# A change to a kernel

A Trainium2 kernel in raw Bass. Each change is traced through the code before it is run; then its result is given, and at the end why.

## The inputs

From the reference program:

~~~python
D_MODEL = 1024
BATCH = 1
SEQ = 1024
DEPTH = 2
GRID_W = 64
CTX_LEN = 256
W_CONV = D_MODEL
W_LRU = D_MODEL
W_EVEN = W_CONV + W_LRU
N_LRU_HEADS = 8
LRU_HEAD_DIM = W_LRU // N_LRU_HEADS
CONV_WIDTH = 31
CONV_PAD = (15, 15)
SHORT_CONV_WIDTH = 4
SHORT_CONV_PAD = (2, 1)
LRU_C = 8.0
W_POOL = 2 * D_MODEL
POOL_WINDOWS = (2, 4, 8, 16)
N_POOL_GROUPS = len(POOL_WINDOWS)
POOL_GROUP_DIM = W_POOL // N_POOL_GROUPS
N_EVEN = (DEPTH + 1) // 2
N_ODD = DEPTH // 2
RMS_EPS = 1e-6
LN_EPS = 1e-5
PLE_DIM = 256
N_MIXERS = 2
EPS = 1e-6
GLA_HEADS = 4
GLA_KEY_DIM = D_MODEL // 2
GLA_VAL_DIM = D_MODEL
GLA_DK = GLA_KEY_DIM // GLA_HEADS
GLA_DV = GLA_VAL_DIM // GLA_HEADS
GLA_GATE_RANK = 16
GLA_GATE_NORMALIZER = 16.0
GLA_CHUNK = 64
GLA_IN = 2 * GLA_KEY_DIM + 2 * GLA_VAL_DIM + GLA_GATE_RANK
FOX_HEADS = 16
FOX_WIDTH = D_MODEL
FOX_HD = FOX_WIDTH // FOX_HEADS
FOX_BLOCK = 128
FOX_IN = 4 * FOX_WIDTH + FOX_HEADS
N_GLA = (DEPTH + 1) // 2
N_FOX = DEPTH // 2
def setup_inputs(seed=0):
    out = dict(first_inputs(seed))
    for name, value in second_inputs(seed + 1).items():
        if name != "x":
            out[name + "_2"] = value
    return out
def setup_inputs(seed=0):
    import zlib
    import numpy as np
    out = dict(_drawn_inputs(seed))
    spreads = {}
    factors = {'ev_conv_b': 8.0,
     'ev_ln_g': 5.155,
     'ev_ln_b': 8.0,
     'ev_b_r': 8.0,
     'ev_b_i': 8.0,
     'od_scale': 2.907,
     'norm_mixer_2': 2.912,
     'gla_o_norm_2': 5.949,
     'fox_q_norm_2': 8.0,
     'fox_k_norm_2': 8.0,
     'ple_norm_2': 8.0,
     'final_norm_2': 2.715}
    for name, (base, spread) in spreads.items():
        noise = np.random.default_rng([zlib.crc32(name.encode()), seed]).standard_normal(out[name].shape)
        drawn = base * np.exp(spread * noise) if base else spread * noise
        out[name] = __import__('jax').numpy.asarray(drawn.astype(out[name].dtype))
    for name, factor in factors.items():
        out[name] = (out[name] * factor).astype(out[name].dtype)
    return out
~~~

## The kernel

This version passes the check below. Parts that the changes do not touch are left out, as marked.

~~~python
import numpy as np
import concourse.bass as bass
from concourse import mybir
F32, F32R, BF16 = mybir.dt.float32, mybir.dt.float32r, mybir.dt.bfloat16
ALU, ACT, AX = mybir.AluOpType, mybir.ActivationFunctionType, mybir.AxisListType
P = 128
D = 1024
T = 1024
C = 256
KT = D // P
TC = T + C
HALF = 512
# ... lines 13 to 54 left out
class Line:
# ... lines 56 to 66 left out
    def repeat(self, times, steps, body):
        start = self.base + self.k
        with self.eng.Fori(0, times) as i:
            self.base, self.k = start + i * steps, 0
            body(i)
            assert self.k == steps, (self.k, steps)
        self.base, self.k = start + times * steps, 0
def build(nc, dram, out):
# ... lines 75 to 80 left out
    def S(name):
        if name not in sems:
            sems[name] = nc.alloc_semaphore(name)
        return sems[name]
# ... lines 85 to 147 left out
    ps = nc.alloc_psum_tensor("ps", [P, 8, HALF], F32)
# ... lines 149 to 153 left out
    def bank(b, lo=0, hi=HALF):
# ... lines 155 to 250 left out
    STEPS_AT = {}
    for j, halves in enumerate((range(0, 5), range(5, 10), range(11, 18), range(18, 24))):
        STEPS_AT |= {h: (j, ks) for h, ks in spread(list(range(8)), list(halves)).items()}
    STEPS_AT |= {5: (1, [0, 1]), 6: (1, [2]), 7: (1, [3, 4]), 8: (1, [5]), 9: (1, [6, 7])}
    STEPS_LAST = {h: x for h, x in STEPS_AT.items() if h < 11}
    STEPS_LAST |= {h: (2, ks) for h, ks in spread(list(range(8)), list(range(11, 22))).items()}
# ... lines 257 to 274 left out
    def low_part(p, i, hh):
        if isinstance(p, int) and p == 7:
# ... lines 277 to 306 left out
    def _(sp):
# ... lines 308 to 329 left out
        def at_least(sem, v):
            if not isinstance(v, int) or v > 0:
                sp.wait_ge(S(sem), v)
                sp.sem_inc(S("begun"), 1)
# ... lines 334 to 351 left out
        def load_tile(name, i, j, at, w, widths, before=0):
            sp.wait_ge(S("w_split"), first[name] + before + j + i * len(widths) + 1)
            if name == "w_fox_in":
                sp.sem_inc(S("begun"), 1)
# ... lines 356 to 358 left out
        def fox_pair(i, widths):
            for j, w in enumerate(widths):
                if j == 3 and not (isinstance(i, int) and i == 0):
# ... lines 362 to 364 left out
            if isinstance(i, int) and i == 0:
# ... lines 366 to 369 left out
            if not (isinstance(i, int) and i == 0):
# ... lines 371 to 418 left out
    def _(pool):
# ... lines 420 to 427 left out
        def split_tile(name, i, j, w, widths, before):
            n = first[name] + before + j + i * len(widths)
            b = wbuf(name, j)
            if name == "w_gla_in" and j == 4:
                pool.wait_ge(S("g_att"), i + 1)
                for q in range(2):
                    pool.sem_inc(S("begun"), 1)
# ... lines 435 to 442 left out
            pool.sem_inc(S("begun"), 1)
# ... lines 444 to 498 left out
    def _(pe):
# ... lines 500 to 509 left out
        def project(s, dst, hi, lo, kts=8, off=0, kt0=0, ready=None, chunks=None, start=True, stop=True,
                    ks=None):
            for k in ks or range(kts):
# ... lines 513 to 515 left out
                for c0, cn, o in chunks or [(0, HALF, dst[:, 0:HALF]), (HALF, HALF, dst[:, HALF:2 * HALF])]:
                    src = o[1:] if isinstance(o, tuple) else (hi, lo)
                    o = o[0] if isinstance(o, tuple) else o
# ... lines 519 to 569 left out
        def two_tiles(name, after, tiles, evacuated, takes):
            steps = [(0, q, k) for q in range(2) for k in range(KT)]
            for k in range(KT + 4):
                steps += [(1, 0, k)] if k < KT else []
                steps += [(1, 1, k - 4)] if k >= 4 else []
            for c, q, k in steps:
# ... lines 576 to 761 left out
                        pe.wait_ge(S(ring), 2 * i + q + 1)
                    take(nm, i, j)
                    project(j % 2, slot(q), hi, lo, ready=ready if q == 0 else None, start=(p_ == 0),
                            stop=(p_ == len(parts) - 1)).then_inc(S("w_used"), 1)
                    j += 1
        def y_ready(part, k):
            pe.wait_ge(S("o_gs"), 8 * part + 2 + k + 1)
        def odd_groups(part):
            nm = "w_odd_in_" + "ab"[part]
            def group(i, chase=False):
                g = 2 * part + i
                act = lambda n: pe.wait_ge(S("o_act"), 8 * g + n)
                yev = lambda n: pe.wait_ge(S("o_y"), 4 * g + n)
                if chase:
                    act(7)
                    yev(3)
                    two_tiles("eout", nm, [(0, 0), (1, 2)], lambda c: half_added("eout", 12 + c),
                              [lambda: take(nm, i, 0), lambda: take(nm, i, 1)])
                for j in range(2 if chase else 0, 4):
                    (act, yev)[j % 2](7 + j // 2 if j % 2 == 0 else 3 + j // 2)
                    take(nm, i, j)
                    project(j % 2, slot(j), h_hi, h_lo).then_inc(S("w_used"), 1)
                for n, (kind, j) in enumerate(ODD_ORDER):
                    take(nm, i, 4 + n)
                    if kind == 0:
                        act((9, 11, 13, 14)[j])
                        project(n % 2, slot(2 * j % 4), h_hi, h_lo).then_inc(S("w_used"), 1)
                    else:
                        act(10) if j == 0 else act(12) if j == 1 else yev(3 + j)
                        if j == 0:
                            pe.wait_ge(S("o_d"), 4 * g + 4)
                        project(n % 2, slot((2 * j + 1) % 4), d_hi, d_lo, kts=4).then_inc(S("w_used"), 1)
            if part == 0:
                group(0, chase=True)
                group(1)
            else:
                with pe.Fori(0, 2) as i:
                    group(i)
            pe.wait_ge(S("w_used"), first["w_odd_out_" + "ab"[part]] + 2)
            end(pe)
        def out_phase(part, nm, after):
            out_pair(nm, 0, [(y_hi, y_lo, lambda k: y_ready(part, k))], "x_added", 2)
            with pe.Fori(0, 3) as i:
                out_pair(nm, i + 1, [(y_hi, y_lo, None)], "x_added", 2)
            pe.wait_ge(S("w_used"), first[after] + 2)
            end(pe)
        odd_groups(0)
        pe.wait_ge(S("o_y"), 4 * 1 + 7)
        out_phase(0, "w_odd_out_a", "w_odd_in_b")
        pe.wait_ge(S("x_added"), 2 + KT)
        odd_groups(1)
        pe.wait_ge(S("o_y"), 4 * 3 + 7)
        out_by_halves("oout_b", "w_odd_out_b", lambda c: (lambda k: y_ready(1, k)) if c == 0 else None, (y_hi, y_lo))
        def gla_free(c):
            half_added("oout_b", 12 + c)
        two_tiles("oout_b", "w_gla_rank", [(wbuf("w_gla_rank", 0), 4), (wbuf("w_gla_in", 0), 0)], gla_free,
                  [lambda: take("w_gla_rank", 0, 0), lambda: take("w_gla_in", 0, 0)])
        def gla_values(i):
            def part(blk, ks):
                o = bank(4 + blk // 2, blk % 2 * DV, (blk % 2 + 1) * DV)
                for k in ks:
                    c = slice(k % 4 * DV, (k % 4 + 1) * DV)
                    b = wbuf("w_gla_in", 2 + k // 4)
                    w1, w2 = wh[b][:, c], wl[b][:, c]
                    x1 = h_hi[:, k * T + blk * P:k * T + (blk + 1) * P]
                    x2 = h_lo[:, k * T + blk * P:k * T + (blk + 1) * P]
                    pe.matmul(o, x1, w1, start=(k == 0), stop=False)
                    pe.matmul(o, x1, w2, start=False, stop=False)
                    last = pe.matmul(o, x2, w1, start=False, stop=(k == KT - 1))
                return last
            take("w_gla_in", i, 2)
            for blk in range(0, 8, 2):
                part(blk, range(4))
            take("w_gla_in", i, 3)
            for blk in range(0, 8, 2):
                part(blk, range(4, 8))
            for blk in range(1, 8, 2):
                last = part(blk, range(8))
            return last
        def gla_head(i, begun=False):
# ... lines 842 to 848 stand in the diff
                                     alr[0:16, b * HALF:(b + 1) * HALF], start=True, stop=True)
                last.then_inc(S("g_lg"), 1)
            gates()
            for j in range(1 if begun else 0, 2):
                if begun:
                    half_added("oout_b", 15)
                take(nm, i, j)
                project(wbuf(nm, j), slot(j), h_hi, h_lo).then_inc(S("w_used"), 1)
            pe.wait_ge(S("g_ab"), i + 1)
            gla_values(i).then_inc(S("w_used"), 2)
            pe.wait_ge(S("g_kdec"), i + 1)
            for b in range(8):
                last = pe.matmul(slot(0)[:, b * P:(b + 1) * P], kin[:, b * P:(b + 1) * P],
                                 qin[:, b * P:(b + 1) * P], start=True, stop=True)
            last.then_inc(S("g_pe"), 1)
            for b in range(8):
                last = pe.transpose(slot(1)[:, b * P:(b + 1) * P], kdec[:, b * P:(b + 1) * P], ident)
            last.then_inc(S("g_pe"), 1)
            pe.wait_ge(S("g_kdt"), i + 1)
            for r in range(4):
                if r >= 2:
                    pe.wait_ge(S("g_st"), 16 * i + 4 * (r - 1) + 1)
                for c in range(4):
                    n = 4 * r + c
                    lo = 64 * (n % 2)
                    last = pe.matmul(kv_at(n), kdt[lo:lo + 64, (n // 2) * P:(n // 2 + 1) * P],
                                     vt[lo:lo + 64, (n // 2) * DV:(n // 2 + 1) * DV], start=True, stop=True)
                last.then_inc(S("g_kv"), 1)
                if r == 0:
                    pe.wait_ge(S("g_kdt"), i + 1)
                if r == 1:
                    pe.wait_ge(S("g_causal"), 2 * i + 2)
                if r in (1, 3):
                    for b in range(4 * (r // 2), 4 * (r // 2) + 4):
                        pe.wait_ge(S("g_st"), 16 * i + 2 * b + 2)
                        for v in range(2):
                            o = slot(v)[:, b * P:(b + 1) * P]
                            pe.matmul(o, vt[:, b * DV + v * P:b * DV + (v + 1) * P], att[:, b * P:(b + 1) * P],
                                      start=True, stop=False)
                            for c in range(2):
                                n = 2 * b + c
                                if n == 0:
                                    continue
                                last = pe.matmul(slot(v)[:, b * P + c * 64:b * P + c * 64 + 64],
                                                 st[:, (n % 8) * DV + v * P:(n % 8) * DV + (v + 1) * P],
                                                 qin[:, b * P + c * 64:b * P + c * 64 + 64], start=False, stop=(c == 1))
                        last.then_inc(S("g_o"), 1)
            pe.wait_ge(S("g_st"), 16 * i + 16)
            take(nm, i, 4)
            project(wbuf(nm, 4), slot(2), h_hi, h_lo).then_inc(S("w_used"), 1)
            pe.wait_ge(S("g_sq"), i + 1)
            for b in range(2):
                for v in range(2):
                    last = pe.matmul(bank(6 + b), ones, osq[:, v * T + b * HALF:v * T + (b + 1) * HALF],
                                     start=(v == 0), stop=(v == 1))
            last.then_inc(S("g_ss"), 1)
            take(nm, i, 5)
            pe.wait_ge(S("g_g0"), i + 1)
            project(wbuf(nm, 5), slot(2), h_hi, h_lo).then_inc(S("w_used"), 1)
        gla_head(0, begun=True)
        with pe.Fori(0, 3) as i:
            gla_head(i + 1)
        pe.wait_ge(S("w_used"), first["w_gla_out"] + 2)
        end(pe)
        pe.wait_ge(S("g_go"), 5)
        out_by_halves("gout", "w_gla_out", lambda c: (lambda k: pe.wait_ge(S("g_y"), k + 1)) if c == 0 else None,
                      (y_hi, y_lo))
        def ple(r, before):
            nm, name = f"w_ple_{r}", f"ple{r}"
            after = "w_fox_gate" if r == 0 else None
            base = first[nm]
            pe.wait_ge(S("p_split"), r + 1)
            for c in range(2):
                for m in range(8):
                    t = 8 * c + m
                    if t < 3:
                        half_added(before, (13, 15, 15)[t])
                    else:
                        pe.wait_ge(S("p_added"), 16 * r + t - 2)
                    o = bank(2 * (t % 3)), bank(2 * (t % 3) + 1)
# ... lines 929 to 948 left out
        def at_least(sem, v):
            if not isinstance(v, int) or v > 0:
# ... lines 951 to 965 left out
        def project_next(n, h, steps):
            if h not in steps:
                return
            j, ks = steps[h]
            if isinstance(n, int) and n == 0 and j == 0:
                return
            if ks and ks[0] == 0:
                if j == 0:
                    at_least("f_g", n)
                elif j < 3:
                    at_least("f_raw", 3 * n + j)
                else:
                    at_least("f_raw", 3 * n + 3)
                take("w_fox_in", n, j)
            for k in ks:
                last = project(j % 2, slot(3), h_hi, h_lo, ks=(k,))
            if ks and ks[-1] == 7:
                last.then_inc(S("w_used"), 1)
# ... lines 984 to 1001 left out
            B, (c, b, q0, q1) = pair_buf[par], queries(i)
            banks_free("S", p, i, like)
            r = 2 * set_of("S", like, i)
            keys, n = slice(b * P, (b + 1) * P), q1 - q0
            for hh in range(2):
                for x, y in (("kh", "qh"), ("kh", "ql"), ("kl", "qh")):
                    rows = slice(64 * hh, 64 * hh + 64)
                    last = pe.matmul(bank(r + hh, 0, n), B[x][rows, keys], B[y][rows, q0:q1],
                                     start=(x + y == "khqh"), stop=(x == "kl" and b < 4 * c))
            if b >= 4 * c:
                for hh in range(2):
                    last = pe.matmul(bank(r + hh, 0, P), tri[:, :], idb[:, :], start=False, stop=True)
            last.then_inc(S("f_st"), 1)
        def values(p, par, i):
            c, b, q0, q1 = queries(i)
            at_least("f_pl", 24 * p + 2 * i + 2)
            if i == 0:
                at_least("f_vl", p + 1)
            if b == 0:
                at_least("f_ln", 4 * p + 2 * c)
                at_least("f_yg", 4 * p + 2 * c)
            n = q1 - q0
            for hh in range(2):
                o = bank(4 + hh, q0 - c * HALF, q1 - c * HALF)
                x = 2 * (i % 2) + hh
                pe.matmul(o, v_block(0, b, hh), pth[x][:, 0:n], start=(b == 0), stop=False)
                pe.matmul(o, v_block(0, b, hh), low_part(p, i, hh)[:, 0:n], start=False, stop=False)
                last = pe.matmul(o, v_block(1, b, hh), pth[x][:, 0:n], start=False, stop=(b == 4 * c + 3))
            last.then_inc(S("f_pv"), 1)
        def norms(n, par, j, like):
            pe.wait_ge(S("f_sq"), 2 * n + j + 1)
            banks_free("N", n, j, like)
            r = 2 * set_of("N", like, j)
            x = pair_buf[par][("qh_f", "kh_f")[j]]
            for c in range(2):
                last = pe.matmul(bank(r + c), heads, x[:, c * HALF:(c + 1) * HALF], start=True, stop=True)
            last.then_inc(S("f_ss"), 1)
        def turn_values(p, like):
            pe.wait_ge(S("f_raw"), 3 * p + 3)
            banks_free("T", p, 0, like)
            o = slot(set_of("T", like, 0))
            for b in range(8):
                last = pe.transpose(o[:, b * P:(b + 1) * P], v_f[:, b * P:(b + 1) * P], ident)
            last.then_inc(S("f_vt"), 1)
        def early_out(t, ks):
            base = first["w_fox_out"]
            if ks[0] == 0:
                if t == 0:
                    pe.wait_ge(S("f_g"), 8)
                pe.wait_ge(S("w_split"), base + t + 3)
            last = project(wbuf("w_fox_out", t), None, h_hi, h_lo, chunks=[(0, HALF, out_bank("fout", t))], ks=ks,
                           ready=(lambda k: pe.wait_ge(S("yf_ready"), k + 1)) if t == 0 else None)
            if ks[-1] == KT - 1:
                last.then_inc(S("w_used"), 1)
        def window(p, par, like, attend=True, carry=True, project_more=True):
            n, npar = p + 1, 1 - par
            for h in range(24):
                if not attend and h == 10:
                    pe.wait_ge(S("f_c"), 1)
                    for b in range(8):
                        last = pe.transpose(bank(4, 16 * b, 16 * b + 16), fz[2][0:16, b * P:(b + 1) * P],
                                            ident[0:16, 0:16])
                    last.then_inc(S("f_ct"), 1)
                if attend and h % 2 == 0 and (project_more or h == 0):
                    scores(p, par, h // 2, like)
                if attend and h == 0:
                    if carry:
                        values(p - 1, 1 - par, NU - 1)
                    turn_values(p, like)
                if not project_more and h % 2 == 0 and h // 2 + 1 < NU:
                    scores(p, par, h // 2 + 1, like)
                if not project_more and h < KT:
                    if h == 0:
                        at_least("f_raw", 3 * p + 3)
                        take("w_fox_in", p, 3)
                    last = project(1, slot(3), h_hi, h_lo, ks=(h,))
                    if h == KT - 1:
                        last.then_inc(S("w_used"), 1)
                if not project_more and h in EARLY_AT:
                    early_out(*EARLY_AT[h])
# ... lines 1082 to 1093 stand in the diff
            window(2 * i + 1, 1, 1)
            window(2 * i + 2, 0, 2)
        window(5, 1, 1)
        window(6, 0, 2)
        window(7, 1, 7, project_more=False)
        values(7, 1, NU - 1)
        end(pe)
        early_out(1, (6, 7))
        pe.wait_ge(S("f_add"), 24 * 8)
        out_by_halves("fout", "w_fox_out", lambda c: lambda k: pe.wait_ge(S("yf_ready"), 8 * c + k + 1), (h_hi, h_lo),
                      done=2)
        ple(1, "fout")
        pe.wait_ge(S("w_used"), TILES + 2)
        end(pe)
        half_stats("ple1", 1)
        begin(pe, "end")
    @block.scalar
    def _(act):
        line = Line(act, S("act_line"))
        A = act.activation
        def rsqrt(dst, src, n, eps):
            line(A(dst, src, ACT.Ln, bias=eps[:, 0:1], scale=1.0 / n))
            return A(dst, dst, ACT.Exp, scale=-0.5)
        def p_load(layer):
            for k in range(2):
                r = (2 * layer + k) * P
                act.dma_start(pf[:, 2 * k:2 * k + 2, :],
                              dram["pT"][r:r + P, :].rearrange("p (c t) -> p c t", c=2)).then_inc(S("p_loaded"), 16)
        def half_rs(name, c):
            n = 2 * NORM[name] + c
            act.wait_ge(S("half_stats"), n + 1)
            o = half_factor(name, c)
            line(A(o, stat_bank(name, c), ACT.Ln, bias=eps6[:, 0:1], scale=1.0 / D))
            A(o, o, ACT.Exp, scale=-0.5).then_inc(S("half_rs"), 1)
        def squares_of(name, t, skip=()):
            n = 16 * NORM[name] + t
            if name in ADD:
                act.wait_ge(S("r_added"), 16 * ADD[name] + t + 1)
            else:
                act.wait_ge(S("p_added"), 16 * int(name[-1]) + t + 1)
            if t >= 2:
                act.wait_ge(S("half_sq_used"), n - 1)
            A(sq_half(t), xh(*divmod(t, 8)), ACT.Square).then_inc(S("half_sq"), 1)
        def half_rs2(c):
            act.wait_ge(S("rs2_in"), c + 1)
            line(A(th(3), th(3), ACT.Ln, bias=eps6[:, 0:1], scale=1.0 / D))
            A(th(3), th(3), ACT.Exp, scale=-0.5).then_inc(S("rs2"), 1)
        def half_high(name, c, k):
            n = h_base(name, c) + k
            act.wait_ge(S("n_scaled"), n + 1)
            if name == "eout":
                ins = A(hcol(h_hi, c, k), th(4 + k % 2), ACT.Identity, bias=modv[:, 48 + 2 * k:49 + 2 * k])
            else:
                ins = A(hcol(h_hi, c, k), th(4 + k % 2), ACT.Copy)
            ins.then_inc(S("n_high"), 1)
        def load_x(src):
            for c in range(2):
                act.dma_start(xr[:, 8 * c * HALF:8 * (c + 1) * HALF].rearrange("p (k t) -> p k t", k=KT),
                              src.rearrange("(k p) t -> p k t", p=P)[:, :, c * HALF:(c + 1) * HALF])\
                    .then_inc(S(f"x_half{c}"), 16)
        def store_x(c, k0, k1):
            act.dma_start(x_d.rearrange("(k p) t -> p k t", p=P)[:, k0:k1, c * HALF:(c + 1) * HALF],
                          xr[:, (8 * c + k0) * HALF:(8 * c + k1) * HALF].rearrange("p (k t) -> p k t", k=k1 - k0))\
                .then_inc(S("x_stored"), 16)
        act.wait_ge(S("vec_loaded"), 16)
        act.wait_ge(S("consts"), 1)
        A(silp[:, :].rearrange("p (k m) -> p k m", m=32)[:, :, 0:2],
          V("c", 0, 16).rearrange("p (k v) -> p k v", v=2), ACT.Silu).then_inc(S("silc"), 1)
        def mod_row(c):
            act.wait_ge(S("mod_used"), c + 1)
            if c >= 2:
                act.wait_ge(S("mod_turned"), c - 1)
            A(mrow[c % 2][:, :], bank(2 + c % 2) if c < NEARLY else bank(7 - c % 2), ACT.Copy).then_inc(S("mod_row"), 1)
        line(A(lt[0][:, :], V("lam", 0, 16), ACT.Abs))
        A(lt[0][:, :], lt[0][:, :], ACT.Exp, scale=-1.0).then_inc(S("lam_exp"), 1)
        for k in range(KT):
            act.wait_ge(S(("x_loaded", "x_more")[k // 4]), 16)
            if k >= 2:
                act.wait_ge(S("x_sq_used"), k - 1)
            A(squares[:, (k % 2) * T:(k % 2 + 1) * T], col(xr, k), ACT.Square).then_inc(S("x_sq"), 1)
# ... lines 1174 to 1413 left out
        act.wait_ge(S("f1_new"), 8)
# ... lines 1415 to 1422 left out
        for k in (0, 4):
            act.wait_ge(S("f1_new"), 8 + k + 4)
# ... lines 1425 to 1512 left out
        def at_least(sem, v):
            if not isinstance(v, int) or v > 0:
# ... lines 1515 to 1554 left out
        def weigh(p, par, i, like):
# ... lines 1556 to 1561 left out
            for hh in range(2):
                x = 2 * (i % 2) + hh
                act.wait_ge(S("f_exp"), 24 * p + 2 * i + hh + 1)
                if isinstance(p, int) and p == 7 and i > 1:
# ... lines 1566 to 1577 left out
        def window(p, par, like, attend=True, carry=True, project_more=True):
            n, npar = p + 1, 1 - par
            for h in range(24):
                raw_at = (5, 10, 22 if isinstance(n, int) and n == 7 else 18)
# ... lines 1582 to 1643 left out
    def _(dve):
# ... lines 1645 to 1742 left out
        def even_head(i, between):
# ... lines 1744 to 1770 left out
            acc, begun, last = [slot(2), slot(3)], [False, False], 0
            taps = CONV_FIRST if i is None else CONV
            for n, (j, a) in enumerate(taps):
                s, w = upad[:, j:j + T], V("conv_w", 8 * j + h)
                if not begun[a]:
# ... lines 1776 to 1791 left out
                begun[a], last = True, a
# ... lines 1793 to 1953 left out
            v3 = lambda t: t[:, :].rearrange("p (r c) -> p r c", c=80)
            for i in range(2):
                g = 2 * part + i
                w0 = first[nm] + 2 + 12 * i
                if i == 1:
                    dve.wait_ge(S("w_used"), w0)
                for j in range(4):
                    for b in range(2):
                        dve.wait_ge(S("o_u"), 8 * g + 2 * j + b + 1)
                        bufs = [pa, pb]
                        line(TT_(v3(pa)[:, :, 1:80], v3(up)[:, :, 0:79], v3(up)[:, :, 1:80], ALU.add))
                        cur, a, z = 0, 1, 80
                        for e in range(g):
                            s = 1 << e
                            a, z = a + s, z - s
                            line(TT_(v3(bufs[1 - cur])[:, :, a:z], v3(bufs[cur])[:, :, a - s:z - s],
                                     v3(bufs[cur])[:, :, a + s:z + s], ALU.add))
                            cur = 1 - cur
                        p3 = v3(bufs[cur])[:, :, 8:72]
                        rc = V("rcount", 64 * g, 64).unsqueeze(1).to_broadcast((P, 8, 64))
                        line(TT_(p3, p3, rc, ALU.mult))
                        o3 = v3(bufs[1 - cur])[:, :, 8:72]
                        line(TT_(o3, p3, v3(up)[:, :, 8:72], ALU.subtract))
                        dve.sem_inc(S("o_up"), 1)
                        dh = d_hi[:, j * T + b * HALF:j * T + (b + 1) * HALF]
                        dl = d_lo[:, j * T + b * HALF:j * T + (b + 1) * HALF]
                        r3 = lambda t: t.rearrange("p (r c) -> p r c", c=64)
                        line(dve.tensor_copy(r3(dh), o3))
                        line(TT_(r3(dl), o3, r3(dh).bitcast(F32), ALU.subtract))
                    dve.sem_inc(S("o_d"), 1)
                for j in range(4):
                    dve.wait_ge(S("w_used"), w0 + 5 + ODD_ORDER.index((1, j)))
                    dve.wait_ge(S("o_act"), 8 * g + 13 + j)
                    t = gs[j % 2][:, :]
                    m = 4 * i + j
                    STT(out=t, in0=slot((2 * j + 1) % 4), scalar=V("od_scale", 8 * part + m), in1=t,
                        op0=ALU.mult, op1=ALU.mult).then_inc(S("o_y"), 1)
                    dve.wait_ge(S("o_y"), 4 * g + j + 5)
                    line(dve.tensor_copy(col(y_hi, m), t))
                    line(TT_(col(y_lo, m), t, col(y_hi, m).bitcast(F32), ALU.subtract))
                    dve.sem_inc(S("o_gs"), 1)
            end(dve)
        begin(dve, "odd_a")
        dve.sem_inc(S("o_gs"), 2)
        line(dve.memset(up[:, :], 0.0))
        dve.sem_inc(S("o_up"), 1)
        odd_groups(0)
        begin(dve, "oout_a")
        residual(lambda m: mod(1, 0, 2, m), "w_odd_out_a")
        end(dve)
        begin(dve, "odd_b")
        odd_groups(1)
        begin(dve, "oout_b")
        fg2, fgn = lt[0][:, 0:8], lt[1][:, 0:8]
        line(TT_(fg2, V("final_g", 0, 8), V("final_g", 0, 8), ALU.mult))
        line(TT_(fgn, V("final_g", 0, 8), V("norm_mixer", 0, 8), ALU.mult))
        def both_norms(c):
            half_rs("oout_b", c)
            dve.wait_ge(S("scaled_stats"), c + 1)
            line(dve.tensor_copy(th(3), bank(4 + c)))
            line(TT_(th(3), th(3), bank(6 + c), ALU.mult))
            TT_(th(3), th(3), bank(6 + c), ALU.mult).then_inc(S("rs2_in"), 1)
        def both_factors(c):
            dve.wait_ge(S("rs2"), c + 1)
            line(TT_(th(3), th(3), bank(6 + c), ALU.mult))
        def final_x(c, k):
            dve.wait_ge(S("n_scaled"), h_base("oout_b", c) + k + 1)
            STT(out=xh(c, k), in0=xh(c, k), scalar=V("final_g", k), in1=bank(6 + c), op0=ALU.mult, op1=ALU.mult)\
                .then_inc(S("f1_new"), 1)
        for c in range(2):
            for m in range(8):
                half_residual("oout_b", "w_odd_out_b", c, m, lambda m: mod(1, 0, 2, m))
                if c == 1 and m == 0:
                    dve.wait_ge(S("scaled_stats"), 1)
                half_square("oout_b", c, m, bank(4 + c), lambda m: fg2[:, m:m + 1])
                if m == 7:
                    summed()
                if c == 1 and m == 1:
                    both_norms(0)
                if c == 1 and m == 3:
                    both_factors(0)
                if c == 1 and m in AT_BOTH:
                    norm_tiles("oout_b", 0, AT_BOTH[m], lambda k: fgn[:, k:k + 1], th(3))
        for k in range(KT):
            final_x(0, k)
        both_norms(1)
        both_factors(1)
        norm_tiles("oout_b", 1, range(KT), lambda k: fgn[:, k:k + 1], th(3))
        for k in range(KT):
            final_x(1, k)
        dve.wait_ge(S("h_ready"), h_base("oout_b", 2))
        dve.wait_ge(S("f1_new"), 16)
        end(dve)
        begin(dve, "gla")
        dve.sem_inc(S("g_go"), 1)
        line(dve.memset(cmask[:, :], 1.0))
        line(dve.memset(cmask[:, :].rearrange("p (n c) -> p n c", c=CH)[:, :, 0:1], 0.0))
        def gla_head(i):
            wu = lambda n: dve.wait_ge(S("w_used"), first["w_gla_in"] + 2 + n + 6 * i)
            line(dve.memset(att[:, :], 0.0))
            line(dve.memset(st[:, 0:DV], 0.0))
            dve.wait_ge(S("g_lg"), i + 1)
            TS(cum[:, :], slot(3), V("b_a", i), 0.0, ALU.add, ALU.min).then_inc(S("g_min"), 1)
            dve.wait_ge(S("g_te"), i + 1)
            line(TT_(te[:, :], cum[:, :], te[:, :], ALU.subtract))
            dve.tensor_tensor_scan(out=cum[:, :], data0=cmask[:, :], data1=te[:, :], initial=0.0,
                                   op0=ALU.mult, op1=ALU.add).then_inc(S("g_cum"), 1)
            dve.wait_ge(S("g_exp"), 4 * i + 1)
            wu(1)
            line.go(STT(out=qin[:, :], in0=slot(0), scalar=DK ** -0.5, in1=te[:, :], op0=ALU.mult, op1=ALU.mult))
            dve.wait_ge(S("g_exp"), 4 * i + 3)
            wu(2)
            line(TT_(kin[:, :], slot(1), kdec[:, :], ALU.mult))
            c3 = cum[:, :].rearrange("p (n c) -> p n c", c=CH)
            TT_(kdec[:, :].rearrange("p (n c) -> p n c", c=CH), c3[:, :, CH - 1:CH].to_broadcast((P, 16, CH)),
                c3, ALU.subtract).then_inc(S("g_cl"), 1)
            dve.wait_ge(S("g_exp"), 4 * i + 4)
            TT_(kdec[:, :], slot(1), kdec[:, :], ALU.mult).then_inc(S("g_kdec"), 1)
            dve.wait_ge(S("g_pe"), 2 * i + 1)
            for q in range(2):
                r = slice(64 * q, 64 * q + 64)
                line.go(dve.tensor_copy(att[r, :].rearrange("p (b c) -> p b c", b=8)[:, :, 64 * q:64 * q + 64],
                                        slot(0)[r, :].rearrange("p (b c) -> p b c", b=8)[:, :, 64 * q:64 * q + 64]))
            line.sync()
            dve.sem_inc(S("g_att"), 1)
            dve.sem_inc(S("g_st"), 1)
            for n in range(15):
                if n % 4 == 0:
                    dve.wait_ge(S("g_kv"), 4 * i + n // 4 + 1)
                if n + 1 >= 8:
                    if (n + 1) % 2 == 0:
                        dve.wait_ge(S("g_o"), 8 * i + (n + 1 - 8) // 2 + 1)
                STT(out=st[:, ((n + 1) % 8) * DV:((n + 1) % 8 + 1) * DV], in0=st[:, (n % 8) * DV:(n % 8 + 1) * DV],
                    scalar=dec[:, n:n + 1], in1=kv_at(n),
                    op0=ALU.mult, op1=ALU.add).then_inc(S("g_st"), 1)
                dve.wait_ge(S("g_st"), 16 * i + n + 2)
            dve.wait_ge(S("g_rs"), i + 1)
            for v, y in enumerate((kdec, kin)):
                line.go(STT(out=y[:, :], in0=slot(v), scalar=V("o_norm", v), in1=cum[:, :], op0=ALU.mult, op1=ALU.mult))
            line.sync()
            dve.sem_inc(S("g_go"), 1)
            for v, (y, sem) in enumerate(((kdec, "g_g0"), (kin, "g_g1"))):
                dve.wait_ge(S(sem), i + 1)
                line(TT_(y[:, :], y[:, :], (att, kdt)[v][:, :], ALU.mult))
                line(dve.tensor_copy(col(y_hi, 2 * i + v), y[:, :]))
                line(TT_(col(y_lo, 2 * i + v), y[:, :], col(y_hi, 2 * i + v).bitcast(F32), ALU.subtract))
                dve.sem_inc(S("g_y"), 1)
        line.repeat(4, 2 + 1 + 2 + 2 + 8, gla_head)
        end(dve)
        begin(dve, "gout")
        out_by_halves("gout", "w_gla_out", lambda k: V("ple_norm", k), lambda: p_split(0))
        end(dve)
        def ple(r, factor):
            name = f"ple{r}"
            begin(dve, name)
            for t in range(16):
                c, m = divmod(t, 8)
                dve.wait_ge(S("p_sig"), 16 * r + t + 1)
                o = bank(2 * (t % 3))
                line(TT_(o, o, th(2 + t % 2), ALU.mult))
                TT_(xh(c, m), o, xh(c, m), ALU.add).then_inc(S("p_added"), 1)
                dve.wait_ge(S("p_added"), 16 * r + t + 1)
                half_square(name, c, m, xs_half(c))
                if m == 7:
                    summed()
                if c == 1 and m in AT_TILE:
                    if m == min(AT_TILE):
                        half_rs(name, 0)
                    factor(0, AT_TILE[m])
# ... lines 2123 to 2141 left out
        def at_least(sem, v):
            if not isinstance(v, int) or v > 0:
# ... lines 2144 to 2159 left out
        def maxima(n, j, like):
# ... lines 2161 to 2168 left out
            for hh in range(2):
                o = bank(r + hh, 0, (hi - lo) * P)
                at_least("f_max", 24 * n + 2 * j + hh - 1)
                dve.sem_inc(S("begun"), 1)
# ... lines 2173 to 2176 left out
        def add_scores(p, i, like):
# ... lines 2178 to 2181 left out
            if not (isinstance(p, int) and p == 7):
# ... lines 2183 to 2358 left out
~~~

## The check

Each version is built for the chip and then run in the instruction-level simulator with its race detector on. The run must end, and the outputs must be finite and agree with the reference within bounds. A version can fail by a data race, a semaphore race, a deadlock, NaN or inf, wrong values, a read of memory that it has not written, or a refusal by the build. The simulator fills memory that was never written with NaN and refuses most reads of bytes that still belong to an earlier tile.

## Change 1, to the kernel above

~~~diff
--- before.py
+++ after.py
@@ -842,7 +842,8 @@
             nm = "w_gla_in"
             def gates():
                 pe.wait_ge(S("g_alr"), 1)
-                pe.wait_ge(S("g_go"), i + 1)
+                if not begun:
+                    pe.wait_ge(S("g_go"), i + 1)
                 pe.wait_ge(S("a2_loaded"), 16 * i + 16)
                 for b in range(2):
                     last = pe.matmul(bank(6 + b), a2s[0:16, :],
@@ -1082,12 +1083,16 @@
                 if attend and h % 2 == 1 and h > 1:
                     values(p, par, h // 2 - 1)
                 if project_more:
+                    steps = STEPS_LAST if isinstance(n, int) and n == 7 else STEPS_AT
+                    if h == 11:
+                        project_next(n, h, steps)
                     for kind, j in NEXT_AT.get(h, []):
                         if kind == "N":
                             norms(n, npar, j, like + 1)
                         else:
                             maxima(n, npar, j, like + 1)
-                    project_next(n, h, STEPS_LAST if isinstance(n, int) and n == 7 else STEPS_AT)
+                    if h != 11:
+                        project_next(n, h, steps)
         window(-1, 1, -1, attend=False)
         window(0, 0, 0, carry=False)
         with pe.Fori(0, 2) as i:
~~~

### Trace

1. The diff, in order.
   - Hunk 1, PE `gla_head`: `pe.wait_ge(S("g_go"), i + 1)` is kept only when `begun` is false. Head 0 loses it. It touches the first writes of banks 6 and 7 from `a2s` and `alr`.
   - Hunk 2a, PE `window`: `steps` names the same table choice as before. At h = 11 `project_next` now runs before the `NEXT_AT[11]` loop.
   - Hunk 2b: at every other h, `project_next` stays after that loop. It touches slot(3), `f_raw`, `w_used`, `f_ss` and the banks of `norms`.

2. Hunk 1, what the wait ordered. The head-0 value is 1, raised by `dve.sem_inc(S("g_go"), 1)` after `begin(dve, "gla")`. Before that, DVE passes `dve.wait_ge(S("f1_new"), 16)`. The last DVE readers of banks 6 and 7 are `final_x(c, k)`, with `in1=bank(6 + c)`. The removed wait therefore put all sixteen `final_x` reads before `matmul(bank(6 + b), ...)`. Heads 1 to 3 still wait for 2, 3 and 4, and `g_go` still ends at 5, so `pe.wait_ge(S("g_go"), 5)` is met.

3. Is bank 6 still ordered? `final_x(0, 0..7)` precede `norm_tiles("oout_b", 1, ...)` on DVE. The rank tile's c = 1 steps consume the h columns of that second half. `g_alr` follows the rank tile, since `alr` is its evacuated result. DVE is strict FIFO, so later normalized columns follow the earlier reads. Bank 6 is ordered through the rank data.

4. Is bank 7 ordered? `final_x(1, k)` is issued after all of `norm_tiles(..., 1, ...)`. The rank tile needs only those normalized columns, so its data alone does not follow the eight reads of bank 7. PE might start `matmul(bank(7), ...)` during, say, `final_x(1, 5)`. The Trainium skill, page "PSUM — Partial Sum Buffer", says a TensorE write with a VectorE read in one bank and quadrant is a collision. This is the sharp suspicion, and only another link can close it.

5. The other link is ACT. Its printed lines wait for `f1_new` 8, then in `for k in (0, 4)` for `8 + k + 4`: 12 at k = 0 and 16 at k = 4. Each `final_x` increments `f1_new` on completion, eight for half 0 and eight for half 1. ACT past the second trip has therefore seen every read of bank 7 complete. If ACT raises `g_alr` after that trip, PE is ordered behind all sixteen reads without `g_go`. The lines that raise `g_alr` are left out. The printed lines neither place it before that wait nor show an overlap, so the point stays a residual risk.

6. Other things head 0 took from `g_go`. `a2s` keeps `a2_loaded` >= 16, and `alr` keeps `g_alr` >= 1. The j = 1 projection into slot(1) keeps `half_added("oout_b", 15)` and its `take`. Values in banks 4 to 7 remain behind `g_ab` >= 1. The score matmuls remain behind `g_kdec` >= 1, raised by DVE inside `gla_head`, far after the removed point. Only the gate banks lose a direct wait.

7. DVE reads slot(3) next through `dve.wait_ge(S("g_lg"), i + 1)`, so an earlier gate matmul is still consumed only after completion. No wait in the opposite direction was added; head 0 gains no deadlock.

8. Hunk 2 at h = 11. `STEPS_AT` begins the j = 2 group at 11, so `ks[0] == 0` and `project_next` waits `f_raw` >= 3n + 2 and takes tile 2. For n = 0 that is 2, for n = 4 it is 14, for n = 7 it is 23. The ACT window has `raw_at` 5, 10 and 18 (22 at n = 7), so the second raw evacuation belongs to h = 10.

9. Can that wait stall for work now behind it? Tile 1's last ks are at h = 9, with its `w_used` increment, and both precede h = 11 on PE. In the fully printed order, scores of h = 10 and `values` of h = 11 also precede it. What moves later is the `NEXT_AT[11]` work; if it is `norms(n, npar, 1, ...)`, it needs the second raw tile's squares, hence follows the same evacuation. `NEXT_AT` and the middle of the ACT window are left out, but no printed h = 10 step consumes an h = 11 norm. No cycle appears.

10. Data at h = 11. Projection writes slot(3), banks 6 and 7, whose old reader is covered by `f_raw`. `norms` keeps `f_sq` and `banks_free`; its bank pair comes from `set_of`, left out. TensorE matmuls complete in program order, and each increment stays attached to its matmul. Semaphore totals per window are unchanged. At n = 7 `STEPS_LAST` also starts j = 2 at 11, so the same argument holds; the `project_more=False` window skips the block.

11. Weighing. Hunk 2 only reorders independent PE work behind an evacuation already due. The riskiest access is head 0's matmul into bank 7 against `final_x(1, k)`. The closing candidate is ACT's `f1_new` >= 16 wait ahead of `g_alr`, whose placement is not printed. No printed line shows a failure; the forecast is a pass, with a PSUM race as the main alternative.

Verdict before the run: it passes the check (chance of passing: 64 in 100).

### Result

The version failed with a data race.

~~~text
PsumBankConflict: PSUM bank conflict (core 0): PE WRITE(ps) and the earlier DVE READ(ps) both use PSUM bank 7, partitions 0-31, and nothing orders them: the earlier instruction is DVE instruction #998 and engine PE is only synchronized with DVE instructions through #990.
Prior Instruction I-19066 : DVE TensorScalarPtr wait:S[n_scaled]>=40 out=[dt.float32@t_xr_86_set+7680:[[8192, 128], [1, 512]]] in=[dt.float32@t_xr_86_set+7680:[[8192, 128], [1, 512]], dt.float32@t_vec_55_set+463:[[1153, 128], [1, 1]], dt.float32@ps_set+3584:[[4096, 128], [1, 512]]] op0=AluOpType.mult reverse0=False op1=AluOpType.mult reverse1=False apply_transpose=False is_tensor_scalar_addr=False is_scalar_tensor_tensor=True is_tensor_tensor_scan=False negate_second_output=False  update:S[f1_new]++1
Current Instruction I-8050 :  PE Matmult out=[dt.float32@ps_set+3584:[[4096, 128], [1, 512]]] in=[dt.float32@t_alr_127_set+512:[[1024, 16], [1, 512]], dt.float32@t_a2s_56_set:[[128, 16], [1, 128]]] start_tensor_calc=True stop_tensor_calc=True tile_size=(32, 128) tile_position=(0, 0)  update:S[g_lg]++1
~~~

## Trying a fix

Step 4 found it: the PE write is head 0's gate matmul into bank 7, the DVE read is `final_x(1, 7)` (`n_scaled` 40, `f1_new`++). PE is ordered through #990, short of #998. The b = 1 write needs `f1_new` 16; bank 6 needs nothing.

~~~diff
--- before.py
+++ after.py
@@ -847,4 +847,6 @@
                 pe.wait_ge(S("a2_loaded"), 16 * i + 16)
                 for b in range(2):
+                    if begun and b == 1:
+                        pe.wait_ge(S("f1_new"), 16)
                     last = pe.matmul(bank(6 + b), a2s[0:16, :],
                                      alr[0:16, b * HALF:(b + 1) * HALF], start=True, stop=True)
~~~

All sixteen `final_x` completions count towards `f1_new` 16, so the bank 7 write now follows every read. DVE reaches that count without needing the gates, so no cycle appears, and no increment is added. Remaining risks are an ordering through `begin(dve, "gla")` that head 0 also lost, or a fault in the h = 11 reorder that this race hid. Both rest on left-out lines; a pass is likely. Chance of passing: 82 in 100.

The patched version passed the check.

The run confirms that the b = 1 wait closes the conflict and that bank 6 needed no wait of its own; the patched version was not run on a chip. The patch cures the fault. It gives up the overlap of the bank 7 gate matmul, and of the PE work behind it in program order, with the `final_x(1, k)` reads; head 0 still skips `g_go`, and the bank 6 gate matmul stays ahead of the new wait. The h = 11 move passed with it, but no run tested it alone.

## Why change 1 failed

The rule, from the message and the Trainium skill's PSUM page, is that a TensorE write and a VectorE read of one bank and quadrant may not overlap. By that page, overlap on a chip raises `PSUM_COLLISION` and mostly returns wrong read data; a matmul that finishes first would also overwrite the factor still needed. Before the change, head 0's `g_go` wait ordered the write behind the reads.

The trace in hindsight. Step 4 found the pair. Step 5 then looked for a rescue in ACT's `for k in (0, 4)` wait and supposed that `g_alr` might be raised after it. Had it been raised after the second trip, PE would be ordered through DVE #998; the message has PE ordered only through #990. Step 11 turned that possibility into a forecast of a pass. Its "No printed line shows a failure" gave too little weight to steps 2 and 4: once the wait was removed, no printed line ordered the bank 7 reads before the write.

The printed code gave the better reading. `gates()` waits for `g_alr` and `a2_loaded`, and nothing printed makes the rank result a consumer of `final_x`. Step 3's ordering for bank 6 held: the patched version adds no wait before that bank's write and passes.

To carry over. When a change drops a cross-engine wait before a PSUM write, list the other engines' last reads and writes of that bank and quadrant, and find a chain of completions from each to the new write. A wait on data produced earlier on an engine's queue does not cover accesses issued after that data. Where a link of the chain is in lines that are not shown, the order is open, not established.
